# Two-stage transformer forward pass over 256 tokens with split float32 matmuls

A Trainium2 kernel in Tile, and a series of changes to it. Each change is traced through the code, then its result is given.

The kernel runs 256 tokens of width 1024, held as two 128-row tiles in `self.X`, through two layers of `layer1` (four attention mixers and an MLP) and two of `layer2` (windowed attention, retention and a gated feed-forward). Each operand of a weight matmul is split into a high and a low F32R part, and the products high·high, low·high and high·low are summed in PSUM banks (`both` adds the two halves that `mm_wide` leaves); `Weights.load` fetches weights over the sync queue and splits them on ScalarE and VectorE. Attention work is written as generators in `self.side`: `tick`, called inside the matmul helpers, steps the first two of them, and `until` and `drain` step until the named ones, or all, have ended. SBUF tiles come from tags with a fixed number of slots, and a slot passes on once every access to its tile is done. Semaphores and the order of dependent accesses are generated from the tiles each instruction touches, so a read sees only what was written earlier in the code.

## The inputs

The reference program's inputs, by name, type and shape:

~~~text
x: float32 [1, 256, 1024]
p: float32 [2, 1, 256, 256]
positions: int32 [1, 256]
w_in: float32 [2, 1024, 3404]
b_forget: float32 [2, 4]
lambda_q1: float32 [2, 32]
lambda_k1: float32 [2, 32]
lambda_q2: float32 [2, 32]
lambda_k2: float32 [2, 32]
diff_subln: float32 [2, 64]
sinks: float32 [2, 4]
w_out: float32 [2, 1024, 1024]
norm_pre_mix: float32 [2, 1024]
norm_post_mix: float32 [2, 1024]
norm_pre_mlp: float32 [2, 1024]
norm_post_mlp: float32 [2, 1024]
w_mlp_up: float32 [2, 1024, 4096]
w_mlp_down: float32 [2, 4096, 1024]
w_ple_proj: float32 [2, 256, 1024]
w_ple_gate: float32 [2, 1024, 1024]
rel_bias_2: float32 [32, 18]
w_in_2: float32 [2, 1024, 11648]
b_in_2: float32 [2, 11648]
w_attn_proj_2: float32 [2, 384, 1024]
w_ret_proj_2: float32 [2, 2048, 1024]
w_out_2: float32 [2, 1024, 1024]
ln1_g_2: float32 [2, 1024]
ln1_b_2: float32 [2, 1024]
w_ffn_gate_2: float32 [2, 1024, 2816]
w_ffn_up_2: float32 [2, 1024, 2816]
w_ffn_down_2: float32 [2, 2816, 1024]
ln2_g_2: float32 [2, 1024]
ln2_b_2: float32 [2, 1024]
~~~

## The kernel

This version passes the check below. Parts that the changes do not touch are left out, as marked.

~~~python
import math
from contextlib import ExitStack, nullcontext
import numpy as np
import concourse.bass as bass
import concourse.tile as tile
from concourse import mybir
from concourse._compat import with_exitstack
F32 = mybir.dt.float32
F32R = mybir.dt.float32r
I32 = mybir.dt.int32
AF = mybir.ActivationFunctionType
ALU = mybir.AluOpType
AX = mybir.AxisListType
P = 128
D = 1024
S = 256
DEPTH = 2
NT = S // P
KT = D // P
D_IN = 3404
D_FF = 4096
D_PLE = 256
TOPK = 64
EPS = 1e-6
NEG = -1e30
GONE = -3e38
LAM_INIT = [0.8 - 0.6 * math.exp(-0.3 * i) for i in range(DEPTH)]
TWO_PI = 2.0 * math.pi
N_GROUPS = 3
GROUP_HEADS = 6
RET_HEADS = 4
D_FF_2 = 2816
ALPHA = (2 * DEPTH) ** 0.25
LN_EPS = 1e-5
GN_EPS = 1e-5
# ... lines 36 to 68 left out
class Weights:
    def __init__(self, tc, ctx, raw_bufs, part_bufs):
        self.nc = tc.nc
        self.raw = ctx.enter_context(tc.tile_pool(name="wraw", bufs=raw_bufs))
        self.hi = ctx.enter_context(tc.tile_pool(name="whi", bufs=part_bufs))
        self.lo = ctx.enter_context(tc.tile_pool(name="wlo", bufs=part_bufs))
        self.tc, self.pinned, self.made, self.his = tc, False, [], []
    def load(self, w, kt0, nk, c0, nc_):
        nc = self.nc
        per = max(1, min(nk, 1024 // nc_))
        parts = []
        for k0 in range(0, nk, per):
            kn = min(per, nk - k0)
            raw = self.raw.tile([P, 1024], F32, name="wraw", tag="wraw")
            nc.sync.dma_start(raw[:, :kn * nc_].rearrange("p (k c) -> p k c", k=kn),
                              w[(kt0 + k0) * P:(kt0 + k0 + kn) * P, c0:c0 + nc_].rearrange("(k p) c -> p k c", p=P))
            hi = self.hi.tile([P, 1024], F32R, name="whi", tag="whi")
            lo = self.lo.tile([P, 1024], F32R, name="wlo", tag="wlo")
            n = kn * nc_
            src = raw[:, :n]
            first = nc.scalar.activation(hi[:, :n], src, AF.Copy)
            ins = nc.vector.tensor_tensor(lo[:, :n], src, hi[:, :n].bitcast(F32), op=ALU.subtract)
            if self.pinned:
                self.tc.keep_in_program_order(first)
                self.tc.keep_in_program_order(ins)
            self.made.append(ins)
            self.his.append(first)
            parts.append((hi, lo))
        def get(kt):
            j, r = divmod(kt - kt0, per)
            hi, lo = parts[j]
            return hi[:, r * nc_:(r + 1) * nc_], lo[:, r * nc_:(r + 1) * nc_]
        return get
    def rows(self, w, k0, nk):
        gets = [self.load(w, k, min(2, k0 + nk - k), 0, 1024) for k in range(k0, k0 + nk, 2)]
        return lambda kt: gets[(kt - k0) // 2](kt)
    def cols(self, w, c0, n, nk=KT):
        per = min(nk, 2048 // n)
        gets = [self.load(w, k0, min(per, nk - k0), c0, n) for k0 in range(0, nk, per)]
        return lambda kt: gets[kt // per](kt)
class Net:
    def __init__(self, ctx, tc, a, out):
        self.tc, self.nc, self.a, self.out, self.ctx = tc, tc.nc, a, out, ctx
        pool = lambda name, bufs, **k: ctx.enter_context(tc.tile_pool(name=name, bufs=bufs, **k))
# ... lines 113 to 122 left out
        self.ident = self.keep.tile([P, P], F32, name="ident")
        self.mhalf = self.keep.tile([P, 4], F32, name="mhalf")
        self.nc.gpsimd.memset(self.mhalf, -0.5)
        self.band = {}
        for rows in (64, 32):
            m = self.band[rows] = self.keep.tile([P, P // rows], F32, name=f"band{rows}")
# ... lines 129 to 131 left out
        self.X = [self.keep.tile([P, D], F32, name=f"x{t}") for t in range(NT)]
    def push(self, gen):
        self.side.append(gen)
    def tick(self, n=1, active=2):
        for _ in range(n):
            for gen in self.side[:active]:
                if next(gen, self) is self:
                    self.side.remove(gen)
    def pin(self, ins):
        self.tc.keep_in_program_order(ins)
    def behind(self, first, *then):
        for ins in then:
            if ins.ins.engine == first.ins.engine:
                self.tc.add_manual_dep(ins.ins, first.ins.name, mybir.DependencyInfo(
                    mybir.DependencyClass.NoSync, mybir.DependencyReason.DATA), reason="behind")
    def after(self, z):
        return self.tc.issue_after(z[-1].ins) if z else nullcontext()
    def made(self, n):
        return self.w.made[-n:]
    def order(self, ins, first):
        if self.strict and first:
            self.pin(ins)
    def flush(self):
        while self.late:
            self.late.pop(0)()
    def until(self, *gens):
        while any(g in self.side for g in gens):
            self.tick()
    def drain(self):
        while self.side:
            self.tick()
    def bank(self, pool=None):
        return (pool or self.at).tile([P, 512], F32, name="bank", tag="bank")
    def load_const(self, key, queue=None):
        src = self.a[key]
        t = self.const.tile(list(src.shape), F32, name="c_" + key, tag="c_" + key)
        (queue or self.nc.gpsimd).dma_start(t, src)
        return t
    def row(self, ap):
        t = self.rows.tile([P, D], F32, name="row", tag="row")
        self.pin(self.nc.gpsimd.dma_start(t, ap.partition_broadcast(P)))
        return t
    def rsqrt(self, v, scale, eps):
        nc = self.nc
        n = v.shape[-1]
        y = self.small.tile([P, n], F32, name="ry", tag=f"ry{n}", bufs=6)
        nc.vector.tensor_scalar(y, v, scale, eps, op0=ALU.mult, op1=ALU.add)
        nc.gpsimd.tensor_tensor(y, y, self.mhalf[:, :n], op=ALU.pow)
        return y
    def split(self, src, hi, lo):
        self.nc.scalar.activation(hi, src, AF.Copy)
        self.nc.vector.tensor_tensor(lo, src, hi.bitcast(F32), op=ALU.subtract)
    def new_parts(self, nk, pool=None):
        tiles = [(pool or self.parts).tile([P, 4, 2, S], F32R, name="phl", tag="phl") for _ in range(0, nk, 4)]
        return [(t[:, :, 0, :], t[:, :, 1, :], t) for t in tiles]
    @staticmethod
    def part(parts, kt):
        hi, lo, _ = parts[kt // 4]
        return hi[:, kt % 4, :], lo[:, kt % 4, :]
    def transpose_in(self, src, parts, t, n, k0=0):
        nc = self.nc
        ps = self.bank()
        for j in range(n):
            nc.tensor.transpose(ps[:, j * P:(j + 1) * P], src[:, j * P:(j + 1) * P], self.ident)
        hi, lo, _ = parts[k0 // 4]
        v = ps[:, :n * P].rearrange("p (k c) -> p k c", k=n)
        k0 %= 4
        self.split(v, hi[:, k0:k0 + n, t * P:(t + 1) * P], lo[:, k0:k0 + n, t * P:(t + 1) * P])
    @staticmethod
    def terms(kts, first):
        kts, n = list(kts), 2 if first else 0
        return [(kt, 0, w) for kt in kts[:n] for w in (0, 1)] + [(kt, 1, 0) for kt in kts[:n]] + \
            [(kt, *m) for kt in kts[n:] for m in ((0, 0), (1, 0), (0, 1))]
    def mm_tok(self, ps, parts, t, kts, get, start=True, stop=True, kbase=0):
        nc = self.nc
        sl = slice(t * P, (t + 1) * P)
        terms = self.terms(kts, start)
        for n, (kt, x, w) in enumerate(terms):
            self.order(nc.tensor.matmul(ps, self.part(parts, kt)[x][:, sl], get(kt + kbase)[w], start=start and n == 0,
                                        stop=stop and n == len(terms) - 1), n == 0)
            if n % 12 == 11 or n == len(terms) - 1:
                self.tick()
    def mm_pair(self, pss, parts, t, kts, get, start=True, stop=True, kbase=0, apart=0):
        nc = self.nc
        sl = slice(t * P, (t + 1) * P)
        kts = list(kts)
        n0 = len(kts) - apart
        steps = [(*m, (0, 1)) for m in self.terms(kts[:n0], start)]
        steps += [(*m, (j,)) for j in range(2) for m in self.terms(kts[n0:], False)]
        end = [max(n for n, step in enumerate(steps) if j in step[3]) for j in range(2)]
        for n, (kt, x, w, js) in enumerate(steps):
            for j in js:
                ins = nc.tensor.matmul(pss[j], self.part(parts, kt)[x][:, sl], get(kt + kbase)[w][:, j * 512:(j + 1) * 512],
                                       start=start and n == 0, stop=stop and n == end[j])
                self.order(ins, n == j == 0)
            if n % 6 == 5:
                self.tick()
        return ins
    def mm_rows(self, pss, parts, get, nk=KT, start=True, first=None, left=3):
        n = min(6, nk)
        left = left if first else 0
        segs = [(0, 0, n), (1, 0, nk - n), (0, n, nk), (1, nk - n, nk - left), (1, nk - left, nk)]
        for j, (t, a, b) in enumerate(segs):
# ... lines 235 to 238 left out
            if j == 3 and first:
                first()
    def mm_dim(self, ps, parts, kts, get, c, start=True, stop=True, kbase=0, **kw):
        nc = self.nc
        for n, kt in enumerate(kts):
            xh, xl = self.part(parts, kt)
            wh, wl = get(kt + kbase)
            wh, wl = wh[:, c:c + P], wl[:, c:c + P]
            first, last = start and n == 0, stop and n == len(kts) - 1
            self.order(nc.tensor.matmul(ps, wh, xh, start=first, stop=False, **kw), n == 0)
            nc.tensor.matmul(ps, wh, xl, start=False, stop=False, **kw)
            nc.tensor.matmul(ps, wl, xh, start=False, stop=last, **kw)
        self.tick()
    def mm_wide(self, ps, parts, kts, get, c):
        nc = self.nc
        flat = ps.rearrange("p a s -> p (a s)")
        for n, kt in enumerate(kts):
            both = parts[kt // 4][2][:, kt % 4].rearrange("p a s -> p (a s)")
            self.order(nc.tensor.matmul(flat, get(kt)[0][:, c:c + P], both, start=n == 0, stop=False), n == 0)
        for n, kt in enumerate(kts):
            nc.tensor.matmul(ps[:, 0], get(kt)[1][:, c:c + P], self.part(parts, kt)[0], start=False,
                             stop=n == len(kts) - 1)
        self.tick()
    def wide(self, pool=None):
        return self.bank(pool).rearrange("p (a s) -> p a s", a=2)
    def both(self, dst, ps, b=None):
        if b is None:
            self.nc.scalar.activation(dst, ps[:, 1], AF.Copy)
        else:
            self.nc.scalar.activation(dst, ps[:, 1], AF.Identity, bias=b)
        self.nc.vector.tensor_tensor(dst, ps[:, 0], dst, op=ALU.add)
    def square_sum(self, srcs, pin=False):
        ss = self.small.tile([P, len(srcs)], F32, name="ss", tag="ss")
        for j, s in enumerate(srcs):
            scr = self.wk.tile([P, 512], F32, name="sq", tag="w2")
# ... lines 274 to 277 left out
    def total(self, ss):
        o = self.small.tile([P, 1], F32, name="tot", tag="tot")
        self.nc.vector.tensor_tensor(o, ss[:, 0:1], ss[:, 1:2], op=ALU.add)
        return o
# ... lines 282 to 294 left out
    def soft(self, t, qs, ks, add, scale, nh, sm, nm, sink=None):
        nc = self.nc
        nk = (t + 1) * P
        mx = self.small.tile([P, nh], F32, name="mx", tag="mx")
        pr = self.wk.tile([P, 4, S], F32, name="pr", tag="w4")
# ... lines 300 to 308 left out
        else:
            nc.vector.scalar_tensor_tensor(nm, mx, scale, sink, op0=ALU.mult, op1=ALU.max)
            es = self.small.tile([P, nh], F32, name="es", tag="es")
# ... lines 312 to 320 left out
    def pv(self, t, pr, v, nh, done):
        nc = self.nc
        pts = []
        for kb in range(t + 1):
# ... lines 325 to 327 left out
            pt = self.wk.tile([P, 4, P], F32, name="pt", tag="pt")
# ... lines 329 to 336 left out
    def setup1(self):
# ... lines 338 to 340 left out
        ang = self.wk.tile([P, 2, NT, n], F32, name="ang", tag="sc")
        for t in range(NT):
            self.pin(nc.vector.tensor_scalar(ang[:, 0, t], freq, pos[:, t:t + 1], None, op0=ALU.mult))
        k = self.const.tile([P, NT, n], F32, name="turns")
# ... lines 345 to 355 left out
        sc = self.wk.tile([P, 2, NT, n], F32, name="sincos", tag="sc")
        nc.scalar.activation(sc, ang, AF.Sin)
        self.cs, self.sn = {}, {}
        for d, o in ((64, 0), (32, 32)):
            h = d // 2
            cs = self.const.tile([P, NT, d], F32, name=f"cs{d}")
            sn = self.const.tile([P, NT, d], F32, name=f"sn{d}")
# ... lines 363 to 367 left out
    def setup1b(self):
        nc = self.nc
        lq = self.lq
        le = self.const.tile([P, DEPTH, 2], F32, name="le")
        scr = self.const.tile([P, 32], F32, name="lscr")
        for i in range(DEPTH):
            for j in range(2):
                self.pin(nc.vector.scalar_tensor_tensor(
                    scr, lq[:, i, 2 * j, :], 1.0, lq[:, i, 2 * j + 1, :], op0=ALU.mult, op1=ALU.mult,
                    accum_out=le[:, i, j:j + 1]))
        nc.scalar.activation(le, le, AF.Exp)
        self.neglam = self.const.tile([P, DEPTH], F32, name="neglam")
        nc.vector.tensor_tensor(self.neglam, le[:, :, 1], le[:, :, 0], op=ALU.subtract)
        for i in range(DEPTH):
            nc.vector.tensor_scalar(self.neglam[:, i:i + 1], self.neglam[:, i:i + 1], -LAM_INIT[i], None, op0=ALU.add)
        for i in range(DEPTH):
            self.pin(nc.vector.tensor_scalar(
                self.subln[:, i, :], self.subln[:, i, :], 1.0 - LAM_INIT[i], None, op0=ALU.mult))
    def rope(self, dst, ps, d, t):
# ... lines 387 to 390 left out
        v = self.wk.tile([P, 512], F32, name="rope", tag="w2")
# ... lines 392 to 399 left out
    def finish(self, po, sm, dst):
        nc = self.nc
        rs = self.small.tile([P, 4], F32, name="rsum", tag="rsum")
# ... lines 403 to 405 left out
    def attend(self, t, qT, kT, v, vhead, add, dst, sink=None):
        sm = self.small.tile([P, 4], F32, name="sm", tag="sm")
        nm = self.small.tile([P, 4], F32, name="nm", tag="nm")
        pr = self.soft(t, lambda h: qT[t][:, h % 2, h // 2, :], lambda h: kT[:, h // 2, :(t + 1) * P], add, 0.125, 4,
                       sm, nm, sink)
        yield
        yield from self.pv(t, pr, lambda kb, h: v[kb][:, vhead(h) * 64:vhead(h) * 64 + 64], 4,
                           lambda po: self.finish(po, sm, dst))
    def index(self, t, iqT, ikT, iw, out):
# ... lines 415 to 417 left out
        score = wk.tile([P, S], F32, name="score", tag="sc")
        prev = cm
        for u in range(4):
# ... lines 421 to 425 left out
            rl = wk.tile([P, 2, S], F32, name="rl", tag="w2")
# ... lines 427 to 433 left out
        mx = self.small.tile([P, 8], F32, name="top", tag="top")
# ... lines 435 to 441 left out
        out[t] = score
    def chain(self, *gens):
        for g in gens:
            yield from g
    def differ(self, i, t, qT, kT, v, mix):
# ... lines 447 to 451 left out
        df = wk.tile([P, 4, nk], F32, name="df", tag=f"df{t}")
        for u in range(2):
            sm = self.small.tile([P, 4], F32, name="sm", tag="sm")
            nm = self.small.tile([P, 4], F32, name="nm", tag="nm")
# ... lines 456 to 458 left out
            rs = self.small.tile([P, 4], F32, name="rsum", tag="rsum")
# ... lines 460 to 467 left out
        def norm(po):
            o = wk.tile([P, 4, 64], F32, name="oc", tag="sc")
            sq = wk.tile([P, 4, 64], F32, name="ocs", tag="sc")
            p4 = po.rearrange("p (h e) -> p h e", h=4)
            nc.scalar.activation(o, p4, AF.Copy)
            nc.scalar.activation(sq, p4, AF.Square)
            v4 = self.small.tile([P, 4], F32, name="v4", tag="v4")
            nc.vector.tensor_reduce(v4, sq, axis=AX.X, op=ALU.add)
            r4 = self.rsqrt(v4, 1.0 / 64, EPS)
            nc.vector.tensor_tensor(o, o, r4[:, :, None].to_broadcast([P, 4, 64]), op=ALU.mult)
            nc.vector.tensor_tensor(mix[:, 512:768].rearrange("p (h e) -> p h e", h=4), o,
                                    self.subln[:, i, None, :].to_broadcast([P, 4, 64]), op=ALU.mult)
        yield from self.pv(t, df, lambda kb, h: v[kb][:, h * 64:h * 64 + 64], 4, norm)
    def layer1(self, i, xT):
# ... lines 482 to 485 left out
        def scale(t):
            rstd[t] = self.rsqrt(self.total(self.ssq[t]), 1.0 / D, EPS)
            for d in (64, 32):
                for src, dst in ((self.cs, self.csr), (self.sn, self.snr)):
                    m = wk.tile([P, d], F32, name=f"cr{d}", tag=f"cr{d}")
# ... lines 491 to 494 left out
        else:
            scale(0)
            self.late.append(lambda: scale(1))
        def proj(c0, n, get=None):
            get = get or self.w.cols(w_in, c0, n)
            res = []
            for t in range(NT):
                ps = self.bank(self.acc)[:, :n]
                n0 = 6 if self.early else KT
                self.mm_tok(ps, xT, t, range(n0), get, stop=n0 == KT)
                self.flush()
                if n0 < KT:
                    self.mm_tok(ps, xT, t, range(n0, KT), get, start=False)
                self.early = False
                res.append(ps)
            return res
        def keep(tag, ps, n, t):
            o = wk.tile([P, 256], F32, name=tag, tag=tag)[:, :n]
            nc.scalar.activation(o, ps, AF.Copy, scale=rstd[t])
            return o
        def roped(tag, pss, n, d):
            res = []
            for t in range(NT):
                o = wk.tile([P, 512 if n == 512 else 256], F32, name=tag, tag=tag)[:, :n]
                self.rope(o, pss[t], d, t)
                res.append(o)
            return res
        def q_alone(q, rows=64):
            qT = [wk.tile([P, 2, 2, P], F32, name="qT", tag="qT") for _ in range(64 // rows)]
            self.tr_alone(lambda r: qT[r // 2][:, r % 2], q, 2, rows)
            return qT
        def qT_kT(q, k):
            kT = wk.tile([P, 2, S], F32, name="kT", tag="kT")
            qT = []
            for t in range(NT):
                if q:
                    qT += q_alone(q[t])
                self.tr_heads(kT, k[t], t, 2)
            return qT, kT
        mix = [wk.tile([P, D], F32, name="mix", tag="mix") for _ in range(NT)]
# ... lines 535 to 537 left out
        iqT = [wk.tile([P, 4, S], F32, name="iqT", tag="w4") for _ in range(2)]
# ... lines 539 to 542 left out
        ikT = wk.tile([P, 1, S], F32, name="ikT", tag="ikT")
        iw, bq = [], []
        for t in range(NT):
            ik2 = wk.tile([P, 2, 64], F32, name="ik2", tag="rq")
            nc.vector.tensor_copy(ik2, ik[t][:, None, :].to_broadcast([P, 2, 64]))
            self.tr_heads(ikT, ik2.rearrange("p a b -> p (a b)"), t, 1)
            o = self.small.tile([P, 8], F32, name="iw", tag="iw")
            nc.vector.tensor_scalar(o, ps[t][:, 64:72], rstd[t], 8 ** -0.5 * 64 ** -0.5, op0=ALU.mult, op1=ALU.mult)
            iw.append(o)
            bq.append(keep("bq", ps[t][:, 72:328], 256, t))
        sel = [None] * NT
        for t in range(NT):
            self.push(self.index(t, iqT, ikT, iw[t], sel))
        if i == 0:
            self.setup1b()
        self.pin(nc.scalar.preload_act_table_set("natural_log_exp_and_others"))
        ps = proj(2120, 260)
        nlf = []
        for t in range(NT):
            z = self.small.tile([P, 4], F32, name="bz", tag="bz")
            e = self.small.tile([P, 4], F32, name="be", tag="be")
            o = self.small.tile([P, 4], F32, name="nlf", tag="nlf")
            nc.vector.scalar_tensor_tensor(z, ps[t][:, :4], rstd[t], self.bfor[:, i, :], op0=ALU.mult, op1=ALU.add)
            nc.vector.scalar_tensor_tensor(e, z, -1.0, z, op0=ALU.mult, op1=ALU.min)
            nc.scalar.activation(e, e, AF.Exp)
            nc.scalar.activation(e, e, AF.Ln, bias=1.0)
            nc.vector.tensor_scalar(z, z, 0.0, None, op0=ALU.min)
            nc.vector.tensor_tensor(o, e, z, op=ALU.subtract)
            nlf.append(o)
        cq = roped("rq", [p[:, 4:260] for p in ps], 256, 32)
        ps = proj(1608, 512)
        bk = each(lambda t: keep("bk", ps[t][:, :256], 256, t))
        vb = each(lambda t: keep("v", ps[t][:, 256:], 256, t))
        qTb, kTb = qT_kT(bq, bk)
        def att_b():
            pc = self.bank()
            nc.tensor.matmul(pc[:, 0:4], self.upper[:, :P], nlf[0], start=True, stop=True)
            nc.tensor.matmul(pc[:, 4:8], self.upper[:, P:], nlf[0], start=True, stop=False)
            nc.tensor.matmul(pc[:, 4:8], self.upper[:, :P], nlf[1], start=False, stop=True)
            ncum = self.small.tile([P, 2, 4], F32, name="ncum", tag="ncum")
            nc.vector.tensor_copy(ncum, pc[:, :8].rearrange("p (t h) -> p t h", t=2))
            dec = [wk.tile([P, 4, (t + 1) * P], F32, name="dec", tag=f"df{t}") for t in range(NT)]
            for h in range(4):
                if h % 2 == 0:
                    pr = self.bank()
                o = pr[:, (h % 2) * S:(h % 2 + 1) * S]
                nc.tensor.matmul(o, nlf[0][:, h:h + 1].to_broadcast([P, P]), self.upper, start=True, stop=False,
                                 skip_group_check=True)
                nc.tensor.matmul(o[:, P:], nlf[1][:, h:h + 1].to_broadcast([P, P]), self.upper[:, :P], start=False,
                                 stop=True, skip_group_check=True)
                for t in range(NT):
                    nk = (t + 1) * P
                    nc.vector.scalar_tensor_tensor(dec[t][:, h, :], o[:, :nk], ncum[:, t, h:h + 1],
                                                   self.causal[:, S - nk:], op0=ALU.subtract, op1=ALU.add)
                if h == 1:
                    yield
            yield
            for t in range(NT):
                yield from self.attend(t, qTb, kTb, vb, lambda h: h, lambda h: dec[t][:, h, :], mix[t][:, 256:512])
                yield
                if t == 0:
                    self.transpose_in(mix[t][:, 256:512], mT, t, 2, 2)
        mT = self.new_parts(KT)
        gen_b = att_b()
        self.push(gen_b)
        ps = proj(0, 512)
        q = roped("rq", [p[:, :256] for p in ps], 256, 64)
        k = roped("rk", [p[:, 256:] for p in ps], 256, 64)
        qTa, kTa = qT_kT(q, k)
        ps = proj(512, 256)
        va = each(lambda t: keep("v", ps[t], 256, t))
        def att_a(t):
            yield from self.attend(t, qTa, kTa, va, lambda h: h, lambda h: sel[t][:, :(t + 1) * P], mix[t][:, 0:256])
            if t == 0:
                yield
                self.transpose_in(mix[t][:, :256], mT, t, 2)
        gen_a = self.chain(*each(att_a))
        self.push(gen_a)
        ps = proj(2380, 512)
# ... lines 622 to 632 left out
        for t in range(NT):
            o = wk.tile([P, 2, 2, 64], F32, name="dk2", tag="rk")
# ... lines 635 to 637 left out
        get = self.w.rows(a["w_out"][i], 0, KT)
        pss = [[self.bank(self.acc) for _ in range(2)] for _ in range(NT)]
        m = self.mm_pair(pss[0], mT, 0, range(1), get, stop=False)
        with self.after([m]):
            qTd, kTd = qT_kT(dq, dk2)
        def att_d(t):
            yield from self.attend(t, qTd, kTd, vd, lambda h: h // 2, lambda h: self.window[:, S - (t + 1) * P:],
                                   mix[t][:, 768:1024], self.sink[:, i, :])
        gen_d = [att_d(t) for t in range(NT)]
        for gen in gen_d:
            self.push(gen)
        gmlp = self.row(a["norm_pre_mlp"][i])
        gboth = self.row(a["norm_post_mix"][i])
        self.pin(nc.vector.tensor_tensor(gboth, gboth, gmlp, op=ALU.mult))
        self.transpose_in(mix[1][:, :512], mT, 1, 4)
        self.side.sort(key=lambda gen: gen in (gen_c[1], gen_d[1]))
        self.mm_pair(pss[0], mT, 0, range(1, 4), get, start=False, stop=False)
        self.until(gen_c[0], gen_d[0])
        self.transpose_in(mix[0][:, 512:], mT, 0, 4, 4)
        self.mm_pair(pss[0], mT, 0, range(4, 6), get, start=False, stop=False)
        self.mm_pair(pss[1], mT, 1, range(2), get, stop=False)
        self.mm_pair(pss[0], mT, 0, range(6, 8), get, start=False, apart=2)
        xg = []
        def gain(t):
            o = wk.tile([P, D], F32, name="xg", tag="mix")
            nc.vector.tensor_tensor(o, X[t], gmlp, op=ALU.mult)
            xg.append(o)
        gain(0)
        hT = self.new_parts(KT)
        def norm(t):
            ss = self.square_sum(pss[t])
            u = wk.tile([P, D], F32, name="u", tag="w4")
            for j in range(2):
                sl = slice(j * 512, (j + 1) * 512)
                nc.vector.tensor_tensor(u[:, sl], pss[t][j], gboth[:, sl], op=ALU.mult)
            r = self.rsqrt(self.total(ss), 1.0 / D, EPS)
            for j in range(2):
                sl = slice(j * 512, (j + 1) * 512)
                nc.vector.scalar_tensor_tensor(xg[t][:, sl], u[:, sl], r, xg[t][:, sl], op0=ALU.mult, op1=ALU.add)
                self.transpose_in(xg[t][:, sl], hT, t, 4, 4 * j)
            us[t], rs[t] = u, r
        def update(t):
            u = us[t]
            for j in range(2):
                sl = slice(j * 512, (j + 1) * 512)
                self.pin(nc.vector.scalar_tensor_tensor(u[:, sl], pss[t][j], rs[t], gpost[:, sl], op0=ALU.mult,
                                                        op1=ALU.mult))
            self.pin(nc.vector.tensor_tensor(X[t], X[t], u, op=ALU.add))
        us, rs = [None] * NT, [None] * NT
        self.mm_pair(pss[1], mT, 1, range(2, 4), get, start=False, stop=False)
        self.drain()
        self.transpose_in(mix[1][:, 512:], mT, 1, 4, 4)
        self.mm_pair(pss[1], mT, 1, range(4, 6), get, start=False, stop=False)
        norm(0)
        self.mm_pair(pss[1], mT, 1, range(6, 8), get, start=False, apart=2)
        gain(1)
        gpost = self.row(a["norm_post_mix"][i])
        self.late += [lambda: norm(1), lambda: ahead()]
        NG = D_FF // 512
        first = []
        def ahead():
            self.w.pinned = True
            first.append(self.w.load(a["w_mlp_up"][i], 0, 4, 512, 512))
            self.w.pinned = False
        def up(f):
            if f == 1:
                rest = self.w.load(a["w_mlp_up"][i], 4, 4, 512, 512)
                get = lambda kt: (rest if kt >= 4 else first[0])(kt)
            else:
                get = self.w.cols(a["w_mlp_up"][i], f * 512, 512)
            rT = self.new_parts(4)
            if f == 0:
                ps = [self.bank() for _ in range(NT)]
                def relu2(t):
                    r = wk.tile([P, 512], F32, name="rlu", tag="w2")
# ... lines 713 to 722 left out
            for c in (0, 2):
                r = wk.tile([P, 2, S], F32, name="rlu", tag="w2")
# ... lines 725 to 733 left out
        pin = wk.tile([P, NT, D_PLE], F32, name="pin", tag="w2")
# ... lines 735 to 756 left out
        def norm_mlp(t):
            rr = self.small.tile([P, 2], F32, name="rr", tag="rr")
# ... lines 759 to 762 left out
            u = wk.tile([P, D], F32, name="u", tag="w4")
# ... lines 764 to 779 left out
        pp = [wk.tile([P, D], F32, name="pp", tag="mix") for _ in range(NT)]
# ... lines 781 to 793 left out
        def norm_second():
            with self.tc.issue_after(z0.ins):
                z1 = norm_mlp(1)
            self.behind(z1, *gates[4:])
        self.late.append(norm_second)
        self.ssq = [None] * NT
        def gated(t):
            for j in range(2):
                sl = slice(j * 512, (j + 1) * 512)
                s = wk.tile([P, 512], F32, name="sg", tag="w2")
# ... lines 804 to 816 left out
    def begin(self):
# ... lines 818 to 820 left out
        gr = self.wk.tile([KT, P], F32, name="gr", tag="w2")
        nc.scalar.dma_start(gr, self.a["norm_pre_mix"][0].rearrange("(k p) -> k p", p=P))
        pos_i = self.wk.tile([NT, P], I32, name="pos_i", tag="rq")
        nc.scalar.dma_start(pos_i, self.a["positions"].rearrange("o (t p) -> (o t) p", p=P))
        self.freq = self.load_const("freq", nc.scalar)
        def load(t):
            for sl in half:
                nc.sync.dma_start(self.X[t][:, sl], self.a["x"][0, t * P:(t + 1) * P, sl])
        def constants():
            self.lq = self.wk.tile([P, DEPTH, 4, 32], F32, name="lq", tag="sc")
            q = lambda dst, src: self.pin(nc.gpsimd.dma_start(dst, src))
            self.causal, self.upper, self.window = [self.const.tile([P, 2 * P], F32, name="c_" + k)
                                                    for k in ("causal", "upper", "window")]
            self.subln = self.const.tile([P, DEPTH, 64], F32, name="subln")
            self.bfor, self.sink = [self.const.tile([P, DEPTH, 4], F32, name=k) for k in ("bfor", "sink")]
# ... lines 836 to 846 left out
        pos_f = self.wk.tile([NT, P], F32, name="pos_f", tag="rk")
# ... lines 848 to 851 left out
        cols = self.const.tile([P, KT + NT], F32, name="cols")
        nc.vector.tensor_copy(cols, ps[:, :KT + NT])
        gT, self.pos = cols[:, :KT], cols[:, KT:]
        def take(t, j):
# ... lines 856 to 861 left out
            s = self.wk.tile([P, 4, P], F32, name="xg", tag="w2")
# ... lines 863 to 868 left out
        def squares(t):
            self.ssq[t] = self.square_sum([self.X[t][:, sl] for sl in half], True)
# ... lines 871 to 886 left out
    def block1(self, depth=DEPTH):
        b = dict(w2=5, w4=3, sc=4, rq=4, rk=4, bq=2, bk=2, v=5, cr64=4, cr32=4, qT=5, kT=2, mix=2, ikT=1, pt=2,
                 df0=1, df1=1)
        with self.tc.tile_pool(name="const1", bufs=1) as self.const, Tags(self.tc, "wk1", b) as self.wk:
# ... lines 891 to 895 left out
    def setup2(self):
        nc, a = self.nc, self.a
        self.biasd = [self.dram.tile([P, GROUP_HEADS * 384], F32, name=f"biasd{g}") for g in range(N_GROUPS)]
        one = [self.dram.tile([GROUP_HEADS, 384], F32, name=f"biasr{g}") for g in range(N_GROUPS)]
        rb = self.const.tile([32, 18], F32, name="rb")
        nc.gpsimd.dma_start(rb, a["rel_bias_2"])
        tiles = [self.wk.tile([32, 2, 384], F32, name="bk", tag="w4") for _ in range(3)]
# ... lines 903 to 917 left out
    def layer_norm(self, t, halves, g, b, after):
        nc = self.nc
        y = self.X[t]
        st = self.small.tile([P, 2, 6], F32, name="bst", tag="bst")
# ... lines 922 to 925 left out
        mv = self.small.tile([P, 2], F32, name="mv", tag="mv")
# ... lines 927 to 935 left out
        return z
    def window_heads(self, g, t, h0, nh, qT, kT, v, tab, og, sm, nm):
        nk = (t + 1) * P
        hs = slice(h0, h0 + nh)
# ... lines 940 to 944 left out
    def mix_groups(self, t, og, sm, nm, yT):
        nc, wk = self.nc, self.wk
        lse = self.small.tile([P, 3, 6], F32, name="lse", tag="lse")
        nc.scalar.activation(lse, sm, AF.Ln)
        nc.vector.tensor_tensor(lse, lse, nm, op=ALU.subtract)
        m = self.small.tile([P, 6], F32, name="lm", tag="lm")
# ... lines 951 to 954 left out
        z = self.small.tile([P, 6], F32, name="lz", tag="lz")
        nc.vector.tensor_tensor(z, lse[:, 0, :], lse[:, 1, :], op=ALU.add)
        nc.vector.tensor_tensor(z, z, lse[:, 2, :], op=ALU.add)
        d = self.small.tile([P, 3, 6], F32, name="ld", tag="ld")
# ... lines 959 to 967 left out
    def layer2(self, l, xT):
        nc, a, wk, X = self.nc, self.a, self.wk, self.X
        w_in, b_in = a["w_in_2"][l], a["b_in_2"][l]
        QA, KA, VA, QR, KR, VR, GR, GA, GB = 0, 1152, 2304, 3456, 4480, 5504, 7552, 9600, 10624
        NB = 11648 // P
        btmp = wk.tile([NB, P], F32, name="btmp", tag="sc")
# ... lines 974 to 976 left out
        bT = wk.tile([P, NB], F32, name="bT", tag="bT")
        nc.vector.tensor_copy(bT, ps[:, :NB])
        bias = lambda c: bT[:, c // P:c // P + 1]
        def dim_cols(c0, dst, alone=False):
            get = self.w.cols(w_in, c0, 384)
            for j in range(3):
# ... lines 983 to 993 left out
        sms = [self.small.tile([P, 3, 6], F32, name="sms", tag="sms") for _ in range(NT)]
        nms = [self.small.tile([P, 3, 6], F32, name="nms", tag="nms") for _ in range(NT)]
        for g in range(N_GROUPS):
            br = wk.tile([P, 512], F32, name="bva", tag="bv")[:, :384]
            nc.gpsimd.dma_start(br, b_in[VA + 384 * g:VA + 384 * (g + 1)].partition_broadcast(P))
            tab = wk.tile([P, 6, S], F32, name="tab", tag="tab")
# ... lines 1000 to 1006 left out
            for t in range(NT):
# ... lines 1008 to 1010 left out
                o = wk.tile([P, 512], F32, name="va", tag="v")[:, :384]
# ... lines 1012 to 1014 left out
            kT = wk.tile([P, 3, S], F32, name="kaT", tag="kaT")
            dim_cols(QA + 384 * g, qT, True)
            dim_cols(KA + 384 * g, kT)
            for t in range(NT):
                og[g][t] = wk.tile([P, 6, 64], F32, name="og", tag="og")
# ... lines 1020 to 1024 left out
        R = [dict() for _ in range(RET_HEADS)]
        cs, sn = self.retcs[:, 0, :], self.retcs[:, 1, :]
        def ret_qk(h):
            r = R[h]
            r["dec"] = wk.tile([P, S], F32, name="dec", tag="dec")
            nc.gpsimd.dma_start(r["dec"], a["decay"][:, h, :])
            r["bv"] = wk.tile([P, 512], F32, name="bvr", tag="bv")
            nc.gpsimd.dma_start(r["bv"], b_in[VR + 512 * h:VR + 512 * (h + 1)].partition_broadcast(P))
            for key, c0 in (("q", QR), ("k", KR)):
                get = self.w.cols(w_in, c0 + 256 * h, 256)
                z = wk.tile([P, 2, S], F32, name="roz", tag="pt")
                for j in range(2):
                    ps = self.wide()
                    self.mm_wide(ps, xT, range(KT), get, j * P)
                    self.both(z[:, j], ps, bias(c0 + 256 * h + j * P))
                o = wk.tile([P, 2, S], F32, name="rot", tag="rot")
                u = wk.tile([P, 2, S], F32, name="rou", tag="pt")
                nc.vector.tensor_tensor(o[:, 0, :], z[:, 0], cs, op=ALU.mult)
                nc.vector.tensor_tensor(u[:, 0, :], z[:, 1], sn, op=ALU.mult)
                nc.vector.tensor_tensor(o[:, 1, :], z[:, 0], sn, op=ALU.mult)
                nc.vector.tensor_tensor(u[:, 1, :], z[:, 1], cs, op=ALU.mult)
                nc.vector.tensor_tensor(o[:, 0, :], o[:, 0, :], u[:, 0, :], op=ALU.subtract)
                nc.vector.tensor_tensor(o[:, 1, :], o[:, 1, :], u[:, 1, :], op=ALU.add)
                r[key] = o
        def ret_v(h):
# ... lines 1050 to 1052 left out
            for t in range(NT):
                ps = self.bank()
                self.mm_tok(ps, xT, t, range(KT), get)
                o = wk.tile([P, 512], F32, name="vr", tag="kaT")
                nc.vector.tensor_tensor(o, ps, r["bv"], op=ALU.add)
                parts = [wk.tile([P, 512], F32R, name=n, tag="v") for n in ("vhi", "vlo")]
                self.split(o, *parts)
                r["v"].append(parts)
                if t == 0:
                    r["sc"] = []
                    scp = wk.tile([P, 4, S], F32R, name="scp", tag="tab")
                    for kb in range(NT):
# ... lines 1065 to 1069 left out
                        s = wk.tile([P, S], F32, name="sc", tag="sc")
# ... lines 1071 to 1074 left out
        def ret_out(h):
            r = R[h]
            r["y"] = []
            for t in range(NT):
                ps = self.bank()
                for kb in range(t + 1):
                    for x, w in ((0, 0), (1, 0), (0, 1)):
                        nc.tensor.matmul(ps, r["sc"][kb][x][:, (t - kb) * P:(t - kb + 1) * P], r["v"][kb][w],
                                         start=kb == x == w == 0, stop=kb == t and w == 1)
                st = self.small.tile([P, 6], F32, name="gst", tag="gst")
                mv = self.small.tile([P, 2], F32, name="mv", tag="mv")
# ... lines 1086 to 1088 left out
                nb = self.small.tile([P, 1], F32, name="nb", tag="nb")
                nc.vector.scalar_tensor_tensor(nb, mv[:, 0:1], -1.0, rs, op0=ALU.mult, op1=ALU.mult)
                y = wk.tile([P, 512], F32, name="yr", tag="yr")
                nc.scalar.activation(y, ps, AF.Identity, scale=rs, bias=nb)
                r["y"].append(y)
        def ret_gate(h):
            r = R[h]
            br = wk.tile([P, 512], F32, name="bvg", tag="bv")
            nc.gpsimd.dma_start(br, b_in[GR + 512 * h:GR + 512 * (h + 1)].partition_broadcast(P))
            get = self.w.cols(w_in, GR + 512 * h, 512)
            r["g"] = []
            for t in range(NT):
                ps = self.bank()
                self.mm_tok(ps, xT, t, range(KT), get)
                s = wk.tile([P, 512], F32, name="sgr", tag="sgr")
                nc.vector.tensor_tensor(s, ps, br, op=ALU.add)
                nc.scalar.activation(s, s, AF.Silu)
                r["g"].append(s)
        def ret_gated(h):
            r = R[h]
            r["yb"] = self.new_parts(4, wk)
            for t in range(NT):
                z = wk.tile([P, 512], F32, name="yz", tag="pt")
                nc.vector.tensor_tensor(z, r["y"][t], r["g"][t], op=ALU.mult)
                self.transpose_in(z, r["yb"], t, 4)
        rp = []
        def ret_proj(h):
            if h == 0:
                rp.extend([self.bank(self.acc) for _ in range(2)] for _ in range(NT))
            gw = self.w.rows(a["w_ret_proj_2"][l], h * 4, 4)
            for t in range(NT):
                self.mm_pair(rp[t], R[h]["yb"], t, range(4), gw, start=h == 0, stop=h == RET_HEADS - 1, kbase=h * 4)
        for h in range(RET_HEADS):
            ret_qk(h)
            if h:
# ... lines 1124 to 1128 left out
            ret_gate(h)
        ret_gated(RET_HEADS - 1)
        self.drain()
        mT = self.new_parts(KT)
        wap = a["w_attn_proj_2"][l]
        brs = [self.row(b_in[c0:c0 + D]) for c0 in (GA, GB)]
        for n in range(2):
            sl = slice(512 * n, 512 * n + 512)
            ss = [wk.tile([P, 2, 512], F32, name="gate", tag="w4") for _ in range(NT)]
            def gate(e, t, get):
                ps = self.bank()
                self.mm_tok(ps, xT, t, range(KT), get)
                nc.vector.tensor_tensor(ss[t][:, e], ps, brs[e][:, sl], op=ALU.add)
                nc.scalar.activation(ss[t][:, e], ss[t][:, e], AF.Sigmoid)
            def merge(t):
                ps = self.bank()
                self.mm_tok(ps, yT, t, range(3), gp)
                sa, sb = ss[t][:, 0], ss[t][:, 1]
                nc.vector.tensor_tensor(sb, rp[t][n], sb, op=ALU.mult)
                nc.vector.tensor_tensor(sa, ps, sa, op=ALU.mult)
                nc.vector.tensor_tensor(sa, sa, sb, op=ALU.add)
                self.transpose_in(sa, mT, t, 4, 4 * n)
            get = self.w.cols(w_in, GA + 512 * n, 512)
            for t in range(NT):
                gate(0, t, get)
            if n == 0:
                ret_proj(RET_HEADS - 1)
            get = self.w.cols(w_in, GB + 512 * n, 512)
            gate(1, 0, get)
            gp = self.w.load(wap, 0, 3, 512 * n, 512)
            merge(0)
            gate(1, 1, get)
            merge(1)
        g1, b1 = self.row(a["ln1_g_2"][l]), self.row(a["ln1_b_2"][l])
        get = self.w.rows(a["w_out_2"][l], 0, KT)
        pss = [[self.bank(self.acc) for _ in range(2)] for _ in range(NT)]
        hT = self.new_parts(KT)
        z = []
        def ln1(t):
            with self.after(z):
                z.append(self.layer_norm(t, pss[t], g1, b1, lambda j: self.transpose_in(
                    X[t][:, j * 512:(j + 1) * 512], hT, t, 4, 4 * j)))
        self.mm_rows(pss, mT, get, first=lambda: ln1(0))
        self.late.append(lambda: ln1(1))
        starts = list(range(0, D_FF_2, 512))
        def ff(f0):
            n = min(512, D_FF_2 - f0)
            load = lambda c0, n: [self.w.cols(a[w][l], c0, n) for w in ("w_ffn_gate_2", "w_ffn_up_2")]
            rT = self.new_parts(4, wk)
            hi, lo, _ = rT[0]
            if f0 == 0:
# ... lines 1180 to 1186 left out
                def silu(t):
                    s = wk.tile([P, 512], F32, name="fs", tag="yr")
# ... lines 1189 to 1193 left out
            else:
                for c in range(0, n // P, 2):
                    gets = load(f0 + c * P, 256)
                    s, u = [wk.tile([P, 2, S], F32, name="fs", tag="yr") for _ in range(2)]
# ... lines 1198 to 1224 left out
        def after(t, j):
            sl = slice(j * 512, (j + 1) * 512)
            if last:
                nc.sync.dma_start(self.out[0, t * P:(t + 1) * P, sl], X[t][:, sl])
            else:
                self.transpose_in(X[t][:, sl], nT, t, 4, 4 * j)
        self.z = []
        def ln2(t):
            with self.after(self.z):
                self.z.append(self.layer_norm(t, accs[t], g2, b2, lambda j: after(t, j)))
        self.mm_rows(accs, prev + cur, lambda kt: get(k0 + kt), nk, start=False, first=lambda: ln2(0))
        self.late.append(lambda: ln2(1))
        return nT
    def block2(self, xT, depth=DEPTH):
        b = dict(v=4, bv=1, tab=1, qaT=1, kaT=1, og=6, w4=2, pt=2, rot=3, dec=1, sc=3, yr=2, sgr=2, bT=1, retcs=1, phl=2)
        with Tags(self.tc, "wk2", b) as self.wk:
            self.retcs = self.wk.tile([P, 2, S], F32, name="retcs", tag="retcs")
            self.nc.gpsimd.dma_start(self.retcs, self.a["retcs"])
            self.qaT = self.wk.tile([P, 6, S], F32, name="qaT", tag="qaT")
            self.nc.gpsimd.memset(self.qaT, 0.0)
            for l in range(depth):
                xT = self.layer2(l, xT)
            self.flush()
    def run(self, d1=DEPTH, d2=DEPTH):
        with self.tc.tile_pool(name="parts", bufs=5) as self.parts, \
                self.tc.tile_pool(name="dram", bufs=1, space=bass.MemoryType.DRAM) as self.dram:
            xT = self.block1(d1)
            self.block2(xT, d2)
class Tags:
    def __init__(self, tc, name, bufs):
        self.guard, self.bufs = tc.tile_pool(name=name, bufs=1, reuse_waits="tile"), bufs
    def __enter__(self):
        self.pool = self.guard.__enter__()
        return self
    def __exit__(self, *args):
        return self.guard.__exit__(*args)
    def tile(self, shape, dtype, name, tag):
        return self.pool.tile(shape, dtype, name=name, tag=tag, bufs=self.bufs[tag])
@with_exitstack
def kernel_body(ctx: ExitStack, tc: tile.TileContext, a, out: bass.AP):
    Net(ctx, tc, a, out).run()
_INS = ['x', 'p', 'positions', 'w_in', 'b_forget', 'lambda_q1', 'lambda_k1', 'lambda_q2', 'lambda_k2',
# ... lines 1267 to 1270 left out
_OUTS = [((1, S, D), 'float32')]
def kernel(**inputs):
# ... lines 1273 to 1279 left out
    def add(name, label, value):
        value = _np.ascontiguousarray(value)
        arrays[label] = value
        args[name] = nc.dram_tensor(label, value.shape, _mybir.dt.from_np(value.dtype), kind="ExternalInput").ap()
# ... lines 1284 to 1288 left out
    out = nc.dram_tensor("out_0_dram", shape, _mybir.dt.from_np(_np.dtype(dtype)), kind="ExternalOutput").ap()
# ... lines 1290 to 1294 left out
~~~

## The check

Each version is built for the chip and then run in the instruction-level simulator with its race detector on. The run must end, and the outputs must be finite and agree with the reference within bounds. A version can fail by a data race (a PSUM bank conflict among them), a semaphore race, a deadlock, NaN or inf, wrong values, a read of memory that it has not written, or a refusal by the build. The simulator fills memory that was never written with NaN and refuses most reads of bytes that still belong to an earlier tile. Tile gives a tile its slot at its first write; tiles of one tag take their slots in the order in which the code first writes them, while other ready work may be reordered; a deadlock over slots is found when the kernel is built.

## Change 1, to the kernel above

~~~diff
--- before.py
+++ after.py
@@ -1093,31 +1093,34 @@
                 r["y"].append(y)
         def ret_gate(h):
             r = R[h]
-            br = wk.tile([P, 512], F32, name="bvg", tag="bv")
-            nc.gpsimd.dma_start(br, b_in[GR + 512 * h:GR + 512 * (h + 1)].partition_broadcast(P))
+            r["g"] = wk.tile([P, 4, S], F32, name="sgr", tag="sgr")
             get = self.w.cols(w_in, GR + 512 * h, 512)
-            r["g"] = []
-            for t in range(NT):
-                ps = self.bank()
-                self.mm_tok(ps, xT, t, range(KT), get)
-                s = wk.tile([P, 512], F32, name="sgr", tag="sgr")
-                nc.vector.tensor_tensor(s, ps, br, op=ALU.add)
-                nc.scalar.activation(s, s, AF.Silu)
-                r["g"].append(s)
+            for j in range(4):
+                ps = self.wide()
+                self.mm_wide(ps, xT, range(KT), get, j * P)
+                self.both(r["g"][:, j, :], ps, bias(GR + 512 * h + j * P))
+            for j in (0, 2):
+                nc.scalar.activation(r["g"][:, j:j + 2, :], r["g"][:, j:j + 2, :], AF.Silu)
         def ret_gated(h):
             r = R[h]
             r["yb"] = self.new_parts(4, wk)
+            hi, lo, _ = r["yb"][0]
             for t in range(NT):
-                z = wk.tile([P, 512], F32, name="yz", tag="pt")
-                nc.vector.tensor_tensor(z, r["y"][t], r["g"][t], op=ALU.mult)
-                self.transpose_in(z, r["yb"], t, 4)
+                ps = self.bank()
+                for j in range(4):
+                    nc.tensor.transpose(ps[:, j * P:(j + 1) * P], r["y"][t][:, j * P:(j + 1) * P], self.ident)
+                z = wk.tile([P, 4, P], F32, name="yz", tag="pt")
+                sl = slice(t * P, (t + 1) * P)
+                nc.vector.tensor_tensor(z, ps.rearrange("p (j c) -> p j c", j=4), r["g"][:, :, sl], op=ALU.mult)
+                self.split(z, hi[:, :, sl], lo[:, :, sl])
         rp = []
         def ret_proj(h):
             if h == 0:
-                rp.extend([self.bank(self.acc) for _ in range(2)] for _ in range(NT))
+                rp.extend(self.bank(self.acc) for _ in range(4))
             gw = self.w.rows(a["w_ret_proj_2"][l], h * 4, 4)
-            for t in range(NT):
-                self.mm_pair(rp[t], R[h]["yb"], t, range(4), gw, start=h == 0, stop=h == RET_HEADS - 1, kbase=h * 4)
+            for c in range(8):
+                self.mm_dim(rp[c // 2][:, (c % 2) * S:(c % 2 + 1) * S], R[h]["yb"], range(4), gw, c * P,
+                            start=h == 0 and c % 2 == 0, stop=h == RET_HEADS - 1, kbase=h * 4, skip_group_check=True)
         for h in range(RET_HEADS):
             ret_qk(h)
             if h:
@@ -1131,34 +1134,28 @@
         self.drain()
         mT = self.new_parts(KT)
         wap = a["w_attn_proj_2"][l]
-        brs = [self.row(b_in[c0:c0 + D]) for c0 in (GA, GB)]
-        for n in range(2):
-            sl = slice(512 * n, 512 * n + 512)
-            ss = [wk.tile([P, 2, 512], F32, name="gate", tag="w4") for _ in range(NT)]
-            def gate(e, t, get):
-                ps = self.bank()
-                self.mm_tok(ps, xT, t, range(KT), get)
-                nc.vector.tensor_tensor(ss[t][:, e], ps, brs[e][:, sl], op=ALU.add)
-                nc.scalar.activation(ss[t][:, e], ss[t][:, e], AF.Sigmoid)
-            def merge(t):
-                ps = self.bank()
-                self.mm_tok(ps, yT, t, range(3), gp)
-                sa, sb = ss[t][:, 0], ss[t][:, 1]
-                nc.vector.tensor_tensor(sb, rp[t][n], sb, op=ALU.mult)
-                nc.vector.tensor_tensor(sa, ps, sa, op=ALU.mult)
-                nc.vector.tensor_tensor(sa, sa, sb, op=ALU.add)
-                self.transpose_in(sa, mT, t, 4, 4 * n)
-            get = self.w.cols(w_in, GA + 512 * n, 512)
-            for t in range(NT):
-                gate(0, t, get)
-            if n == 0:
+        for c2 in range(4):
+            s = wk.tile([P, 2, 2, S], F32, name="gate", tag="w4")
+            for n, c0 in enumerate((GA, GB)):
+                get = self.w.cols(w_in, c0 + 256 * c2, 256)
+                for j in range(2):
+                    ps = self.wide()
+                    self.mm_wide(ps, xT, range(KT), get, j * P)
+                    self.both(s[:, n, j, :], ps, bias(c0 + 256 * c2 + j * P))
+                nc.scalar.activation(s[:, n], s[:, n], AF.Sigmoid)
+            if c2 == 0:
                 ret_proj(RET_HEADS - 1)
-            get = self.w.cols(w_in, GB + 512 * n, 512)
-            gate(1, 0, get)
-            gp = self.w.load(wap, 0, 3, 512 * n, 512)
-            merge(0)
-            gate(1, 1, get)
-            merge(1)
+            gp = self.w.load(wap, 0, 3, 256 * c2, 256)
+            ps = self.bank()
+            for j in range(2):
+                self.mm_dim(ps[:, j * S:(j + 1) * S], yT, range(3), gp, j * P)
+            hi, lo, _ = mT[c2 // 2]
+            k0 = 2 * (c2 % 2)
+            flat = lambda n: s[:, n].rearrange("p j c -> p (j c)")
+            nc.vector.tensor_tensor(flat(0), ps, flat(0), op=ALU.mult)
+            nc.vector.tensor_tensor(flat(1), rp[c2], flat(1), op=ALU.mult)
+            nc.vector.tensor_tensor(flat(0), flat(0), flat(1), op=ALU.add)
+            self.split(s[:, 0], hi[:, k0:k0 + 2, :], lo[:, k0:k0 + 2, :])
         g1, b1 = self.row(a["ln1_g_2"][l]), self.row(a["ln1_b_2"][l])
         get = self.w.rows(a["w_out_2"][l], 0, KT)
         pss = [[self.bank(self.acc) for _ in range(2)] for _ in range(NT)]
@@ -1236,7 +1233,7 @@
         self.late.append(lambda: ln2(1))
         return nT
     def block2(self, xT, depth=DEPTH):
-        b = dict(v=4, bv=1, tab=1, qaT=1, kaT=1, og=6, w4=2, pt=2, rot=3, dec=1, sc=3, yr=2, sgr=2, bT=1, retcs=1, phl=2)
+        b = dict(v=4, bv=1, tab=1, qaT=1, kaT=1, og=6, w4=2, pt=2, rot=3, dec=1, sc=3, yr=2, sgr=1, bT=1, retcs=1, phl=2)
         with Tags(self.tc, "wk2", b) as self.wk:
             self.retcs = self.wk.tile([P, 2, S], F32, name="retcs", tag="retcs")
             self.nc.gpsimd.dma_start(self.retcs, self.a["retcs"])
~~~

The retention gate, retention projection and the GA/GB gates are computed with features on partitions instead of tokens, and `sgr` becomes one larger buffer. Two things are to be checked: whether the two halves of each `rp` bank accumulate correctly when only even `c` at `h == 0` sets `start`, and whether the single `sgr` slot is fully read by `ret_gated` before the next `ret_gate` writes it.

`ret_proj` takes four banks at `h == 0`, and `c` writes 256 columns of `rp[c // 2]`. In `mm_dim` only the first of 12 matmuls (4 k tiles, 3 terms) can carry `start`. The Trainium skill's PSUM page says such a matmul clears the written-bits of the whole 2 KiB bank on its quadrants, not the data. At `h == 0` the even `c` clears a bank that holds no sum yet. The odd `c` follows in that bank without `start`: its first matmul meets clear bits and overwrites, the other 11 add. Later heads never set `start`, so each half sums 48 matmuls, and `rp[c2]` is read only after `ret_proj(RET_HEADS - 1)`.

`sgr` now holds one [P, 4, S] tile per head, read by the two multiplies of `ret_gated`. The former two slots held two tiles per head, so a head's gate already waited for the previous head's multiplies, and the diff moves no call in that loop. Those multiplies take their data from their own head's `y` and `g`. The slot passes on after the second one, so nothing live is overwritten.

Verdict: it passes the check.

Result: the version passed the check.

## Change 2, on top of change 1

~~~diff
--- before.py
+++ after.py
@@ -650,12 +650,15 @@
         gboth = self.row(a["norm_post_mix"][i])
         self.pin(nc.vector.tensor_tensor(gboth, gboth, gmlp, op=ALU.mult))
         self.transpose_in(mix[1][:, :512], mT, 1, 4)
-        self.side.sort(key=lambda gen: gen in (gen_c[1], gen_d[1]))
         self.mm_pair(pss[0], mT, 0, range(1, 4), get, start=False, stop=False)
-        self.until(gen_c[0], gen_d[0])
-        self.transpose_in(mix[0][:, 512:], mT, 0, 4, 4)
+        self.mm_pair(pss[1], mT, 1, range(2), get, stop=False)
+        self.until(*gen_c)
+        for t in range(NT):
+            self.transpose_in(mix[t][:, 512:768], mT, t, 2, 4)
         self.mm_pair(pss[0], mT, 0, range(4, 6), get, start=False, stop=False)
-        self.mm_pair(pss[1], mT, 1, range(2), get, stop=False)
+        self.mm_pair(pss[1], mT, 1, range(2, 4), get, start=False, stop=False)
+        self.until(gen_d[0])
+        self.transpose_in(mix[0][:, 768:], mT, 0, 2, 6)
         self.mm_pair(pss[0], mT, 0, range(6, 8), get, start=False, apart=2)
         xg = []
         def gain(t):
@@ -684,11 +687,10 @@
                                                         op1=ALU.mult))
             self.pin(nc.vector.tensor_tensor(X[t], X[t], u, op=ALU.add))
         us, rs = [None] * NT, [None] * NT
-        self.mm_pair(pss[1], mT, 1, range(2, 4), get, start=False, stop=False)
+        norm(0)
+        self.mm_pair(pss[1], mT, 1, range(4, 6), get, start=False, stop=False)
         self.drain()
-        self.transpose_in(mix[1][:, 512:], mT, 1, 4, 4)
-        self.mm_pair(pss[1], mT, 1, range(4, 6), get, start=False, stop=False)
-        norm(0)
+        self.transpose_in(mix[1][:, 768:], mT, 1, 2, 6)
         self.mm_pair(pss[1], mT, 1, range(6, 8), get, start=False, apart=2)
         gain(1)
         gpost = self.row(a["norm_post_mix"][i])
~~~

The output projection waits for `gen_c` and `gen_d` separately, transposing `mix` in narrower pieces, and `norm(0)` moves ahead of `drain()`. Two things are to be checked: whether every k tile of `mT` is written before it is read and enters `pss[0]` and `pss[1]` exactly once, and whether `norm(0)` can take its `w4`, `w2` and bank slots while `gen_d[1]` is unfinished.

`pss[0]` receives k tiles 0, 1–3, 4–5, 6–7 and `pss[1]` receives 0–1, 2–3, 4–5, 6–7: eight each, with `start` left on only in `range(1)` and `range(2)`. The transposes that fill k 0–3 stand before the first changed line. For k 4–5, `until(*gen_c)` ticks until both `differ` generators, whose `norm` writes `mix[:, 512:768]`, have left `self.side`; both t are transposed after it. For k 6–7, `att_d(t)` writes `mix[t][:, 768:1024]`: t = 0 is awaited by `until(gen_d[0])`, t = 1 by `drain()`. Every part is written before its matmuls and added once.

`att_d(1)` calls `soft` once, so it takes one `pr` of the three `w4` slots. `u` takes a second and keeps it until `update(0)`; `gen_d[1]` asks for no other. The two `sq` tiles are scratch among five `w2` slots. Each bank of `norm(0)` is emptied by the `split` into `hT`, and `xg[0]` follows `mix[0]`, whose last transpose precedes `gain(0)`. No input of `norm(0)` comes from `gen_d[1]`, so no circle of waits closes.

Verdict: it passes the check.

Result: the version passed the check.

## Change 3, on top of change 1

This one passes the check and is taken as given; a later change starts from it.

~~~diff
--- before.py
+++ after.py
@@ -556,6 +556,16 @@
         if i == 0:
             self.setup1b()
         self.pin(nc.scalar.preload_act_table_set("natural_log_exp_and_others"))
+        ps = proj(0, 512)
+        q = roped("rq", [p[:, :256] for p in ps], 256, 64)
+        k = roped("rk", [p[:, 256:] for p in ps], 256, 64)
+        qTa, kTa = qT_kT(q, k)
+        ps = proj(512, 256)
+        va = each(lambda t: keep("v", ps[t], 256, t))
+        def att_a(t):
+            yield from self.attend(t, qTa, kTa, va, lambda h: h, lambda h: sel[t][:, :(t + 1) * P], mix[t][:, 0:256])
+        gen_a = self.chain(*each(att_a))
+        self.push(gen_a)
         ps = proj(2120, 260)
         nlf = []
         for t in range(NT):
@@ -601,7 +611,7 @@
                 yield from self.attend(t, qTb, kTb, vb, lambda h: h, lambda h: dec[t][:, h, :], mix[t][:, 256:512])
                 yield
                 if t == 0:
-                    self.transpose_in(mix[t][:, 256:512], mT, t, 2, 2)
+                    self.transpose_in(mix[t][:, :512], mT, t, 4)
         mT = self.new_parts(KT)
         gen_b = att_b()
         self.push(gen_b)
~~~

## Change 4, to the kernel above

~~~diff
--- before.py
+++ after.py
@@ -650,12 +650,15 @@
         gboth = self.row(a["norm_post_mix"][i])
         self.pin(nc.vector.tensor_tensor(gboth, gboth, gmlp, op=ALU.mult))
         self.transpose_in(mix[1][:, :512], mT, 1, 4)
-        self.side.sort(key=lambda gen: gen in (gen_c[1], gen_d[1]))
         self.mm_pair(pss[0], mT, 0, range(1, 4), get, start=False, stop=False)
-        self.until(gen_c[0], gen_d[0])
-        self.transpose_in(mix[0][:, 512:], mT, 0, 4, 4)
+        self.mm_pair(pss[1], mT, 1, range(2), get, stop=False)
+        self.until(*gen_c)
+        for t in range(NT):
+            self.transpose_in(mix[t][:, 512:768], mT, t, 2, 4)
         self.mm_pair(pss[0], mT, 0, range(4, 6), get, start=False, stop=False)
-        self.mm_pair(pss[1], mT, 1, range(2), get, stop=False)
+        self.mm_pair(pss[1], mT, 1, range(2, 4), get, start=False, stop=False)
+        self.until(gen_d[0])
+        self.transpose_in(mix[0][:, 768:], mT, 0, 2, 6)
         self.mm_pair(pss[0], mT, 0, range(6, 8), get, start=False, apart=2)
         xg = []
         def gain(t):
~~~

The first part of the output projection waits for `gen_c` and `gen_d[0]` separately, with narrower transposes of `mix` and earlier `pss[1]` matmuls, while the code from `us, rs` on is kept. Two things are to be checked: whether each k tile of `mT` is accumulated into `pss[1]` exactly once, and whether `gen_c` and `gen_d[0]` have written each `mix` slice before `transpose_in` reads it.

The new lines give `pss[1]` the k tiles of `range(2)` and then of `range(2, 4)`. The kept code after `us, rs = [None] * NT, [None] * NT` still opens with `self.mm_pair(pss[1], mT, 1, range(2, 4), get, start=False, stop=False)`, followed by `range(4, 6)` and `range(6, 8)`. `pss[0]` gets 0, 1–3, 4–5, 6–7 once each, but `pss[1]` gets k tiles 2 and 3 twice. The repeated call issues six more matmuls into each of its two banks. The Trainium skill's PSUM page says a matmul without the first flag adds where the written-bit is set, and earlier terms set it.

`until(*gen_c)` precedes both reads of columns 512–767, `until(gen_d[0])` precedes `mix[0][:, 768:]`, and `drain()` precedes the kept transpose of `mix[1][:, 512:]`, which fills k 6–7 and rewrites k 4–5 with the same data. The slices are ready.

So `mix[1][:, 256:512]`, the output of `att_b` for tokens 128 to 255, counts double in the projection. `norm(1)` scales the whole row and cannot undo two doubled terms of eight. Those tokens carry finite wrong values through `X[1]` to the output.

Verdict: it gives wrong values.

Result: the version gave wrong values.

~~~text
output 0 (1, 256, 1024): relative error 1.224e-01 (under 2e-2 is asked for); farthest at (0, 246, 379): -0.5671005845069885 for 0.2381308525800705
~~~

## Change 5, on top of change 3

~~~diff
--- before.py
+++ after.py
@@ -660,12 +660,15 @@
         gboth = self.row(a["norm_post_mix"][i])
         self.pin(nc.vector.tensor_tensor(gboth, gboth, gmlp, op=ALU.mult))
         self.transpose_in(mix[1][:, :512], mT, 1, 4)
-        self.side.sort(key=lambda gen: gen in (gen_c[1], gen_d[1]))
         self.mm_pair(pss[0], mT, 0, range(1, 4), get, start=False, stop=False)
-        self.until(gen_c[0], gen_d[0])
-        self.transpose_in(mix[0][:, 512:], mT, 0, 4, 4)
+        self.mm_pair(pss[1], mT, 1, range(2), get, stop=False)
+        self.until(*gen_c)
+        for t in range(NT):
+            self.transpose_in(mix[t][:, 512:768], mT, t, 2, 4)
         self.mm_pair(pss[0], mT, 0, range(4, 6), get, start=False, stop=False)
-        self.mm_pair(pss[1], mT, 1, range(2), get, stop=False)
+        self.mm_pair(pss[1], mT, 1, range(2, 4), get, start=False, stop=False)
+        self.until(gen_d[0])
+        self.transpose_in(mix[0][:, 768:], mT, 0, 2, 6)
         self.mm_pair(pss[0], mT, 0, range(6, 8), get, start=False, apart=2)
         xg = []
         def gain(t):
@@ -694,11 +697,10 @@
                                                         op1=ALU.mult))
             self.pin(nc.vector.tensor_tensor(X[t], X[t], u, op=ALU.add))
         us, rs = [None] * NT, [None] * NT
-        self.mm_pair(pss[1], mT, 1, range(2, 4), get, start=False, stop=False)
+        norm(0)
+        self.mm_pair(pss[1], mT, 1, range(4, 6), get, start=False, stop=False)
         self.drain()
-        self.transpose_in(mix[1][:, 512:], mT, 1, 4, 4)
-        self.mm_pair(pss[1], mT, 1, range(4, 6), get, start=False, stop=False)
-        norm(0)
+        self.transpose_in(mix[1][:, 768:], mT, 1, 2, 6)
         self.mm_pair(pss[1], mT, 1, range(6, 8), get, start=False, apart=2)
         gain(1)
         gpost = self.row(a["norm_post_mix"][i])
~~~

The output projection waits for `gen_c` and `gen_d` in separate steps without sorting `self.side`, and `norm(0)` is issued before `drain()`. Two things are to be checked: whether the slots that `norm(0)` takes, `u` in `w4` among them, leave `gen_d[1]` able to finish, and whether each k tile of `mT` is complete when read and added once to each of `pss[0]` and `pss[1]`.

`att_d(1)` calls `soft` once, which takes one `pr` in `w4`, and its `pv` takes `pt` tiles. `w4` has three slots; `u` uses another and holds it until `update(0)`. `norm(0)` also takes two `sq` tiles out of five `w2` slots and two banks, each emptied by the `split` into `hT`. `xg[0]` uses the `mix` slot of `mix[0]`, whose last reader, `transpose_in(mix[0][:, 768:], mT, 0, 2, 6)`, stands before `gain(0)`. `gen_d[1]` reads `qTd`, `kTd` and `vd` and writes into `mix[1]`, which keeps its own slot. Nothing it needs is held back by `norm(0)`, so `drain()` can finish it.

For t = 0, `att_b` transposes `mix[t][:, :512]` into k 0–3; for t = 1, `transpose_in(mix[1][:, :512], mT, 1, 4)` does. `until(*gen_c)` precedes the transposes to k 4–5, `until(gen_d[0])` and `drain()` those to k 6–7 of t = 0 and t = 1. The ranges are 0, 1–3, 4–5, 6–7 for `pss[0]` and 0–1, 2–3, 4–5, 6–7 for `pss[1]`: the old call of `range(2, 4)` after `us, rs` is removed, so each tile is added once.

Verdict: it passes the check.

Result: the version passed the check.
